# A change to a kernel

A Trainium2 kernel in Tile. Each change is traced through the code before it is run; then its result is given, and at the end why.

## The inputs

From the reference program:

~~~python
D_MODEL = 2048
BATCH = 1
SEQ = 256
DEPTH = 1
NSA_HEADS = 8
NSA_KV_HEADS = 2
NSA_GROUP = NSA_HEADS // NSA_KV_HEADS
HEAD_DIM = 128
NSA_DIM = NSA_HEADS * HEAD_DIM
NSA_KV_DIM = NSA_KV_HEADS * HEAD_DIM
CMP_BLOCK = 32
CMP_STRIDE = 16
SEL_BLOCK = 64
SEL_TOPK = 16
WINDOW = 512
WIN_Q_BLOCK = 128
SEL_Q_BLOCK = 64
ROPE_THETA = 10000.0
FORCE_SCORE = 1e9
DN_HEADS = 8
DN_HEAD_DIM = 128
DN_DIM = DN_HEADS * DN_HEAD_DIM
DN_CHUNK = 64
CONV_K = 4
D_FF = -(-(8 * D_MODEL) // (3 * 256)) * 256
NORM_EPS = 1e-6
NEG_INF = -1e30
IN_SPLITS = (NSA_DIM, 6 * NSA_KV_DIM, 3 * NSA_HEADS, 3 * DN_DIM, DN_DIM, DN_HEADS, DN_HEADS, 2 * D_MODEL)
N_IN = sum(IN_SPLITS)
kernel_name = 'hybrid_nsa_gdn_block'
_drawn_inputs = setup_inputs
def setup_inputs(seed: int = 0) -> dict:
    key = jax.random.key(seed)
    ks = jax.random.split(key, 24)
    def nrm(k, shape, fan_in):
        return jax.random.normal(k, shape, jnp.float32) * fan_in ** -0.5
    def gain(k, shape):
        return 1.0 + 0.02 * jax.random.normal(k, shape, jnp.float32)
    dt = jnp.exp(jax.random.uniform(ks[5], (DEPTH, DN_HEADS), jnp.float32, math.log(1e-3), math.log(1e-1)))
    return {
        'x': jax.random.normal(ks[0], (BATCH, SEQ, D_MODEL), jnp.float32),
        'norm1_w': gain(ks[1], (DEPTH, D_MODEL)),
        'w_in': nrm(ks[2], (DEPTH, D_MODEL, N_IN), D_MODEL),
        'conv_w': nrm(ks[3], (DEPTH, CONV_K, 1, 3 * DN_DIM), CONV_K),
        'a_log': jnp.log(jax.random.uniform(ks[4], (DEPTH, DN_HEADS), jnp.float32, 1.0, 16.0)),
        'dt_bias': dt + jnp.log(-jnp.expm1(-dt)),
        'dn_norm_w': gain(ks[6], (DEPTH, DN_HEAD_DIM)),
        'cmp_pe_k': 0.02 * jax.random.normal(ks[7], (DEPTH, CMP_BLOCK, HEAD_DIM), jnp.float32),
        'cmp_w1_k': nrm(ks[8], (DEPTH, CMP_BLOCK * HEAD_DIM, HEAD_DIM), CMP_BLOCK * HEAD_DIM),
        'cmp_w2_k': nrm(ks[9], (DEPTH, HEAD_DIM, HEAD_DIM), HEAD_DIM),
        'cmp_pe_v': 0.02 * jax.random.normal(ks[10], (DEPTH, CMP_BLOCK, HEAD_DIM), jnp.float32),
        'cmp_w1_v': nrm(ks[11], (DEPTH, CMP_BLOCK * HEAD_DIM, HEAD_DIM), CMP_BLOCK * HEAD_DIM),
        'cmp_w2_v': nrm(ks[12], (DEPTH, HEAD_DIM, HEAD_DIM), HEAD_DIM),
        'w_up_nsa': nrm(ks[13], (DEPTH, NSA_DIM, D_MODEL), NSA_DIM),
        'w_up_dn': nrm(ks[14], (DEPTH, DN_DIM, D_MODEL), DN_DIM),
        'w_o': nrm(ks[15], (DEPTH, D_MODEL, D_MODEL), D_MODEL),
        'norm2_w': gain(ks[16], (DEPTH, D_MODEL)),
        'w_ffn_gate': nrm(ks[17], (DEPTH, D_MODEL, D_FF), D_MODEL),
        'w_ffn_up': nrm(ks[18], (DEPTH, D_MODEL, D_FF), D_MODEL),
        'w_ffn_down': nrm(ks[19], (DEPTH, D_FF, D_MODEL), D_FF),
        'norm_f_w': gain(ks[20], (D_MODEL,)),
    }
def setup_inputs(seed=0):
    import zlib
    import numpy as np
    out = dict(_drawn_inputs(seed))
    spreads = {}
    factors = {'norm1_w': 4.38,
     'dn_norm_w': 8.0,
     'cmp_pe_k': 64.0,
     'cmp_pe_v': 64.0,
     'norm2_w': 13.811,
     'norm_f_w': 8.253}
    for name, (base, spread) in spreads.items():
        noise = np.random.default_rng([zlib.crc32(name.encode()), seed]).standard_normal(out[name].shape)
        drawn = base * np.exp(spread * noise) if base else spread * noise
        out[name] = __import__('jax').numpy.asarray(drawn.astype(out[name].dtype))
    for name, factor in factors.items():
        out[name] = (out[name] * factor).astype(out[name].dtype)
    return out
~~~

## The kernel

This version passes the check below. Parts that the changes do not touch are left out, as marked.

~~~python
import math
from contextlib import ExitStack
import concourse.bass as bass
import concourse.tile as tile
from concourse import mybir
F32 = mybir.dt.float32
F32R = mybir.dt.float32r
I32 = mybir.dt.int32
AF = mybir.ActivationFunctionType
OP = mybir.AluOpType
AX = mybir.AxisListType
P = 128
# ... lines 13 to 15 left out
DFF = 5632
NFG = DFF // 512
SEVEN = (18, 19, 20, 21, 10, 11, 12, 13, 14, 15, 16, 17)
LONE = (2, 4, 6, 8, 10)
WO7 = (0, 2, 4, 6)
EPS = 1e-6
ZW = 4288
XW = (4144, 4112, ZW)
# ... lines 24 to 29 stand in the diff
          ("dnw", 128), ("alog", 8), ("dtb", 8)]
def offsets(table):
    o, d = 0, {}
    for n, w in table:
        d[n] = (o, w)
        o += w
    return d, o
class Arena:
# ... lines 38 to 46 left out
    def alloc(self, shape, segs="m", p=P):
        n = math.prod(shape)
        n = (n + 7) // 8 * 8
        for s in segs:
# ... lines 51 to 53 left out
            for i, (o, m) in enumerate(free):
# ... lines 55 to 58 left out
class Buf:
# ... lines 60 to 68 left out
    def free(self):
        f = self.arena.segs[self.seg][1]
        f.append((self.o, self.n))
# ... lines 72 to 78 left out
class Kern:
# ... lines 80 to 84 left out
    def nm(self, s):
        self.uid += 1
        return f"{s}{self.uid}"
    def add(self, gen, lane=0):
        self.lanes[lane].append(gen)
    def pump(self):
        self.pumps += 1
        for q in self.lanes:
            while q:
                try:
                    next(q[0])
                    break
                except StopIteration:
                    q.pop(0)
    def drain(self):
        while any(self.lanes):
# ... lines 101 to 131 stand in the diff
        hi = self.wp.tile([P, 1024], F32R, tag="hi", bufs=self.NH, name=self.nm("hi"))
        lo = self.wp.tile([P, 1088], F32R, tag="lo", bufs=self.NH, name=self.nm("lo"))
        hv = hi[:, :m * w].rearrange("p (k n) -> p k n", n=w)
        lv = lo[:, o:o + m * w].rearrange("p (k n) -> p k n", n=w)
        with self.tc.high_priority(offset=self.HP):
            nc.scalar.activation(hv, v, AF.Copy)
            nc.vector.tensor_tensor(lv, v, hv.bitcast(F32), op=OP.subtract)
        return hv, lv
    def group(self, srcs, acts, w=512, t_outer=False):
        if t_outer:
            ps = [self.aux("mm")[:], self.aux("mm")[:]]
        else:
            bank = self.pmain.tile([P, 2, 512], F32, tag="mm", name=self.nm("mm"))
            ps = [bank[:, t, :] for t in range(2)]
        n = len(srcs)
        tail = []
        for c, src in enumerate(srcs):
            rv = self.load(src, w)
            for h in range(2):
                hv, lv = self.split(rv[h], w)
                parts = []
                for k in range(2):
                    i = c * 4 + h * 2 + k
                    parts.append((w, acts(i), hv, lv, k, i == 0, i == 4 * n - 1))
                if t_outer and 2 * c + h >= 2 * n - 3:
                    tail += parts
                else:
                    for part in parts:
                        for t in range(2):
                            self.nat_mm(ps[t], t, *part)
                self.pump()
        for t in range(2):
            for part in tail:
                self.nat_mm(ps[t], t, *part)
        return ps
# ... lines 167 to 190 stand in the diff
        for ps in self.chunks_t(srcs, acts):
            pass
        if out is None:
            return ps
        self.nc.scalar.activation(out, ps, AF.Copy)
        return out
    def chunks_t(self, srcs, acts):
        nc = self.nc
        ps = self.pmain.tile([P, 2, 512], F32, tag="mm", name=self.nm("mm"))[:, :, 0:256]
        n = len(srcs)
        for c, src in enumerate(srcs):
            rv = self.load(src, 256, nk=8)
            for h in range(2):
                hv, lv = self.split(rv[h], 256, 16 * self.nudge)
                self.nudge = False
                for p in range(3):
                    for k in range(4):
                        a = acts(c * 8 + h * 4 + k)
                        for f in range(2):
                            nc.tensor.matmul(ps[:, f], (hv, hv, lv)[p][:, k, f * P:f * P + P], a[:, p % 2, :],
                                             start=c + h + p + k == 0, stop=c == n - 1 and h + p + k == 6,
                                             skip_group_check=True)
                self.pump()
            yield ps
# ... lines 215 to 220 left out
    def hilo2(self, hi, lo, v):
        self.pin(self.nc.scalar.activation(hi, v, AF.Copy))
        self.nc.vector.tensor_tensor(lo, v, hi.bitcast(F32), op=OP.subtract)
    def nat_mm(self, ps, t, w, a, hv, lv, k, begin, last):
        nc = self.nc
        o = ps[:, :w]
        sl = slice(t * P, (t + 1) * P)
        nc.tensor.matmul(o, a[:, 0, sl], hv[:, k, :], start=begin, stop=False)
        nc.tensor.matmul(o, a[:, 0, sl], lv[:, k, :], start=False, stop=False)
        nc.tensor.matmul(o, a[:, 1, sl], hv[:, k, :], start=False, stop=last)
    def small(self, shape, name, dt=F32, bufs=None):
        kw = {} if bufs is None else dict(tag=name, bufs=bufs)
        tl = self.sp.tile([P] + list(shape), dt, name=self.nm(name), **kw)
        return tl
    def rsqrt(self, v, shape, tag):
# ... lines 236 to 239 left out
        for _ in range(3):
# ... lines 241 to 244 left out
    def pin(self, ins):
        return self.tc.keep_in_program_order(ins)
    def aux(self, name="aux"):
        return self.paux.tile([P, 512], F32, tag="aux", bufs=3, name=self.nm(name))
# ... lines 249 to 254 left out
    def dn_small(self, ab):
        nc, V = self.nc, self.nc.vector
# ... lines 257 to 259 left out
        T = lambda n: self.small(sh, n)
        x, ax, e, den, s, z, q, r, g = [T("dn" + c) for c in "xaedszqrg"]
        eb = T("eb")
        nc.scalar.activation(eb[:], b, AF.Exp, scale=-1.0)
        V.tensor_scalar(eb[:], eb[:], 1.0, None, op0=OP.add)
        self.beta = T("beta")
# ... lines 266 to 270 left out
        nc.scalar.activation(e[:], ax[:], AF.Exp, scale=-1.0)
# ... lines 272 to 283 left out
        for _ in range(7):
# ... lines 285 to 287 left out
        self.gc = T("gc")
        self.egc = T("egc")
# ... lines 290 to 301 left out
        self.brk = T("brk")
        yield
        for _ in range(3):
# ... lines 305 to 313 left out
        for _ in range(6):
            yield
        order = [(t, hg) for t in range(2) for hg in range(2)]
        for i in range(len(order) + 1):
            if i < len(order):
# ... lines 319 to 321 left out
                if t == 0:
                    self.pin(V.tensor_tensor(self.kd[:, hs], E[:, :, 127], self.gc[:, 0, hs], op=OP.subtract))
                for j in range(4):
                    h = hg * 4 + j
                    self.pin(V.tensor_scalar(E[:, j, :], E[:, j, :], self.gc[:, t, h:h + 1], 0.0, op0=OP.subtract, op1=OP.min))
# ... lines 327 to 335 left out
        V = self.nc.vector
# ... lines 337 to 341 left out
    def conv_taps(self, pre, cT, feat0):
        nc, V = self.nc, self.nc.vector
        cw = self.sm["cw"]
        for f in range(4):
            o = (feat0 + f) * 4
            self.pin(nc.scalar.activation(cT[:, f, :], pre[:, f, 0:256], AF.Copy, scale=cw[:, o:o + 1]))
# ... lines 348 to 355 left out
    def prep_k(self, pre, cT, hg):
        nc, V = self.nc, self.nc.vector
# ... lines 358 to 361 left out
        for t in range(2):
# ... lines 363 to 366 left out
            sq = self.ar.alloc([4, 128], "zyxm")
            nc.scalar.activation(sq.ap, bv, AF.Square)
            V.tensor_reduce(ss[:, t, :], sq.ap, axis=AX.X, op=OP.add)
            sq.free()
            banks.append(bv)
# ... lines 372 to 385 left out
        for _ in range(3):
# ... lines 387 to 400 left out
        nc, V = self.nc, self.nc.vector
# ... lines 402 to 446 left out
        for _ in range(2):
# ... lines 448 to 455 left out
        for _ in range(6):
            yield
    def prep_v(self, pre, cT, hg):
        nc, V = self.nc, self.nc.vector
        yield from self.conv_taps(pre, cT, 16 + hg * 4)
        for _ in range(2):
# ... lines 462 to 472 left out
    def prep_q(self, pre, cT, hg):
        nc, V = self.nc, self.nc.vector
# ... lines 475 to 478 left out
        for t in range(2):
# ... lines 480 to 483 left out
            sq = self.ar.alloc([4, 128], "zyxm")
# ... lines 485 to 491 left out
        for _ in range(3):
# ... lines 493 to 502 left out
        for _ in range(2):
            yield
    def dn_main(self):
        nc, V = self.nc, self.nc.vector
# ... lines 507 to 621 left out
    def dn_norm(self, o, t, hg):
        nc, V = self.nc, self.nc.vector
        hs = slice(hg * 4, hg * 4 + 4)
        sq = self.ar.alloc([4, 128], "xwm")
# ... lines 626 to 638 left out
        nc, V = self.nc, self.nc.vector
# ... lines 640 to 649 left out
        nc.scalar.activation(oh, bv, AF.Copy, scale=self.dnwc[:])
        V.scalar_tensor_tensor(ol, bv, self.dnwc[:], oh.bitcast(F32), op0=OP.mult, op1=OP.subtract)
        o.free()
    def rope(self, x):
        V = self.nc.vector
        t = self.ar.alloc([2, 256], "my")
        lo, hi = slice(0, 64), slice(64, 128)
        c, s = (self.cs[n].unsqueeze(1).to_broadcast([P, 2, 256]) for n in ("rc", "rs"))
        self.pin(V.tensor_tensor(t[lo], x[hi], s[hi], op=OP.mult))
        self.pin(V.tensor_tensor(t[hi], x[lo], s[lo], op=OP.mult))
        yield
        self.pin(V.tensor_tensor(x.ap, x.ap, c, op=OP.mult))
        self.pin(V.tensor_tensor(x.ap, x.ap, t.ap, op=OP.add))
        t.free()
        yield
    def nsa_kv(self):
        nc, V = self.nc, self.nc.vector
# ... lines 667 to 675 left out
        for kind, n in ((0, "pek"), (1, "pev")):
            nc.scalar.activation(KH[:, kind, 1024:1056], self.sm[n], AF.Copy)
            V.tensor_tensor(KH[:, kind, 1056:1088], self.sm[n], KH[:, kind, 1024:1056].bitcast(F32), op=OP.subtract)
# ... lines 679 to 681 left out
        for x in (kc, ks, kw):
            for i, _ in enumerate(self.rope(x)):
# ... lines 684 to 697 left out
        for kind in range(2):
            bank = self.paux.tile([P, 512], F32, tag="acc", bufs=1, name=self.nm("hid"))
            for u in range(2):
                rv = self.load(self.t["w1"][kind * 2 + u], 512)
                for h in range(2):
                    hv, lv = self.split(rv[h], 512)
                    for k in range(2):
                        for q in range(2):
# ... lines 706 to 708 left out
                            nc.tensor.matmul(bank[:68, :256], lhs, hv[:, k, cs], start=p == 0, stop=False)
                            nc.tensor.matmul(bank[:68, :256], lhs, lv[:, k, cs], start=False, stop=p == 15)
                    for _ in range(3):
# ... lines 712 to 725 left out
            nc.scalar.activation(y[:], y[:], AF.Tanh, scale=math.sqrt(2.0 / math.pi))
# ... lines 727 to 731 left out
            if kind == 0:
                nc.tensor.matmul(bank[:, :30], self.sm["w2k"], y[:], start=True, stop=True)
                bv = bank[:, :30].rearrange("p (h c) -> p h c", h=2)
                hi, lo = zk[:, 0, :, 256:271], zk[:, 1, :, 256:271]
                nc.scalar.activation(hi, bv, AF.Copy)
                V.tensor_tensor(lo, bv, hi.bitcast(F32), op=OP.subtract)
            else:
# ... lines 739 to 745 left out
                nc.scalar.activation(vcs[0:15], bank[:15, :256], AF.Copy)
                nc.scalar.activation(vcs[64:79], bank[:15, :256], AF.Copy)
                V.tensor_tensor(vcs[32:47], bank[:15, :256], vcs[0:15].bitcast(F32), op=OP.subtract)
    def nsa_q(self):
        nc, V = self.nc, self.nc.vector
        ar = self.ar
        sg, zk = self.gat, self.zk
        self.pin(nc.scalar.activation(sg[:], sg[:], AF.Exp, scale=-1.0))
# ... lines 754 to 762 left out
        for i, x in enumerate(self.qT4):
# ... lines 764 to 775 left out
        def scores(t, h):
            kvh, nk, j = h // 4, P * (t + 1), h % 4
# ... lines 778 to 780 left out
            s = ar.alloc([2, nk])
# ... lines 782 to 795 left out
            V.tensor_reduce(mx[:], s.ap, axis=AX.X, op=OP.max)
            V.tensor_scalar(mx[:], mx[:], -SCALE, None, op0=OP.mult)
            for br in range(2):
                nc.scalar.activation(s[:, br, :], s[:, br, :], AF.Exp, scale=SCALE, bias=mx[:, br:br + 1], accum_out=sm[:, br:br + 1])
# ... lines 800 to 804 left out
        def cmp_softmax(t, kvh):
# ... lines 806 to 808 left out
            V.tensor_reduce(mx[:], sv, axis=AX.X, op=OP.max)
            V.tensor_tensor(sv, sv, self.bc(mx[:], 15), op=OP.subtract)
            nc.scalar.activation(sv, sv, AF.Exp, scale=SCALE)
            V.tensor_reduce(mx[:], sv, axis=AX.X, op=OP.add)
# ... lines 813 to 816 left out
            hi = pw[:, :, 0:64].rearrange("p j (a n) -> p j a n", a=2)[:, :, :, 0:15]
            nc.scalar.activation(hi, sv.unsqueeze(2).to_broadcast([P, 4, 2, 15]), AF.Copy)
            V.tensor_tensor(pw[:, :, 64:79], sv, pw[:, :, 0:15].bitcast(F32), op=OP.subtract)
# ... lines 820 to 826 left out
        def transp(t, h, s):
# ... lines 828 to 834 left out
            nc.scalar.activation(pt.ap, bv[:, 0:2 * nb, :], AF.Copy)
            s.free()
            return pt
        def values(t, h, pt):
            kvh, nb, j = h // 4, t + 1, h % 4
            if j == 0:
                self.ob = self.paux.tile([P, 512], F32, tag="acc", bufs=1, name=self.nm("oacc"))
# ... lines 842 to 848 left out
        def cmp_values(t, kvh):
# ... lines 850 to 856 left out
            nc.scalar.activation(oh, ov, AF.Copy)
            V.tensor_tensor(ol, ov, oh.bitcast(F32), op=OP.subtract)
        heads = [(t, h) for t in range(2) for h in range(8)]
        ss, pts = {}, {}
        for i in range(len(heads) + 5):
# ... lines 862 to 880 left out
            for _ in range(2):
# ... lines 882 to 884 left out
    def build(self):
        ctx, tc, nc, t = self.ctx, self.tc, self.nc, self.t
        V = nc.vector
        self.NH = 3
        self.nudge = False
        self.HP = 600
        self.wp = ctx.enter_context(tc.tile_pool(name="wp", bufs=3))
# ... lines 892 to 896 left out
        self.pmain = ctx.enter_context(tc.tile_pool(name="pmain", bufs=2, space=bass.MemoryType.PSUM))
        self.paux = ctx.enter_context(tc.tile_pool(name="paux", bufs=1, space=bass.MemoryType.PSUM))
        co, cn = offsets(CONSTS)
        so, sn = offsets(SMALLS)
        kept = self.cp.tile([P, 128], F32, name="ident"), self.cp.tile([P, 16], F32, name="n2t")
        loads = []
        self.ones = self.cp.tile([P, 8], F32, name="ones")
        nc.gpsimd.memset(self.ones[:], 1.0)
# ... lines 905 to 913 stand in the diff
        ap_ = actx.enter_context(tc.tile_pool(name="arena", bufs=1))
        self.ar = Arena()
        main = ap_.tile([P, MAIN], F32, name="main")
        views = []
        for n, (table, total), keep in (("consts", (co, cn), kept[0]), ("smalls", (so, sn), kept[1])):
            k = keep.shape[1]
            rest = ap_.tile([P, total - k], F32, name=n)
            loads += [(keep[:], t[n][:, 0:k]), (rest[:], t[n][:, k:])]
            views.append({m: rest[:, o - k:o - k + w] if o else keep[:] for m, (o, w) in table.items()})
# ... lines 923 to 930 left out
        self.ar.add("z", zs_, ZW)
        self.ar.add("w", ws_, 4096)
        self.dn_done = False
        self.odn = self.onsa = None
        self.kT, self.kdn, self.vb, self.qT, self.attnT = {}, {}, {}, {}, {}
        self.cq = self.small([2, 8], "cq")
        xT = self.ar.alloc([16, 256], "x")
        sq = self.ar.alloc([4, 4, 256], "y")
# ... lines 939 to 953 stand in the diff
                        kt = 4 * c + k
                        nw = n1[:, kt:kt + 1]
# ... lines 956 to 962 stand in the diff
            V.tensor_scalar(v[:], ss, 1.0 / D, EPS, op0=OP.mult, op1=OP.add)
            r = self.rsqrt(v[:], [2], name)
            return r
        def row_bcast(r, name):
            bank = self.aux(name)
            for tt in range(2):
                self.pin(nc.tensor.matmul(bank[:, tt * P:(tt + 1) * P], r[:, tt:tt + 1].to_broadcast([P, P]), self.cs["ident"], start=True, stop=True))
# ... lines 970 to 976 left out
        def evac_zab(g, ps):
            w = ZAB_W[g]
            o = 40 if g == 0 else 0
            z0 = sum(ZAB_W[:g]) + o - 40
            for tt in range(2):
                if g == 0:
                    V.tensor_scalar(ab[:, tt, :], ps[tt][:, 0:16], rstd1[:, tt:tt + 1], None, op0=OP.mult)
# ... lines 984 to 998 stand in the diff
            bank = self.aux("ssx")
            for tt in range(2):
                self.pin(nc.tensor.matmul(bank[:, tt:tt + 1], s1[:, tt * P:(tt + 1) * P], self.ones[:, 0:1], start=True, stop=True))
            v = norm_factor(bank[:, 0:2], "r1")
            V.tensor_copy(rstd1[:], v[:])
            xT.free()
            sq.free()
            evac_zab(0, ps[0])
            yield
            evac_zab(1, ps[1])
# ... lines 1009 to 1013 left out
        ps = self.pair(zab[:2], hact, ZAB_W, first)
        self.add(rms1(ps))
        ps = self.group(zab[2], hact, ZAB_W[2])
        evac_zab(2, ps)
# ... lines 1018 to 1038 left out
        unitsw = [([wo(n, g, c) for c in range(2)], scrW[n, i]) for n in range(2) for i, g in enumerate(WO7)]
        def differ(b):
            self.pin(V.tensor_tensor(b[:, 0], b[:, 2], b[:, 0], op=OP.subtract))
            self.pin(V.tensor_tensor(b[:, 2], b[:, 3], b[:, 2], op=OP.subtract))
            yield
            self.pin(V.tensor_tensor(b[:, 3], b[:, 3], b[:, 0], op=OP.subtract))
            self.pin(V.tensor_tensor(b[:, 1], b[:, 1], b[:, 3], op=OP.subtract))
            yield
        def ahead(rounds, segs):
            for begin, units in rounds:
                while self.pumps < begin:
                    yield
                bufs = self.ar.alloc([len(units), 4, 512], segs)
                for j, (srcs, _) in enumerate(units):
                    for c in range(2):
                        self.pin(nc.scalar.dma_start(bufs[:, j, 2 * c:2 * c + 2], srcs[c]))
                    yield
                    yield
                for _ in range(2):
                    yield
                for j in range(len(units)):
                    yield from differ(bufs[:, j])
                for j, (_, dst) in enumerate(units):
                    yield
                    self.pin(nc.scalar.dma_start(dst, bufs[:, j]))
                for _ in range(3):
                    yield
                bufs.free()
        self.add(ahead([(112, unitsw[1:3]), (131, unitsw[4:6])], "m"), 3)
        self.add(ahead([(101, unitsw[0:1]), (112, unitsw[3:4])], "w"), 4)
        self.kvT = [nsaT(g) for g in range(4)]
        self.add(self.nsa_kv(), 1)
        ps = self.group([t["nsav"][c] for c in range(4)], hact)
        self.vn = [self.ar.alloc([512]) for _ in range(2)]
        for tt in range(2):
            nc.scalar.activation(self.vn[tt].ap, ps[tt], AF.Copy, scale=rstd1[:, tt:tt + 1])
# ... lines 1075 to 1078 left out
        for g in range(16):
# ... lines 1080 to 1082 left out
            mg.append(m)
        self.drain()
        v7 = lambda w: w.rearrange("p (m n) -> p m n", n=P)
        temp = lambda n: pb.tile([P, 512], F32, tag="tmp", bufs=4, name=self.nm(n))[:]
        def sums(blk, s):
            a11, a21, a12, a22 = blk
            V.tensor_tensor(s[0], a21, a22, op=OP.add)
            V.tensor_tensor(s[2], a11, a21, op=OP.subtract)
            V.tensor_tensor(s[1], s[0], a11, op=OP.subtract)
            V.tensor_tensor(s[3], a12, s[1], op=OP.subtract)
        def parts(hi, lo, v):
            nc.scalar.activation(hi, v, AF.Copy)
            V.tensor_tensor(lo, v, hi.bitcast(F32), op=OP.subtract)
        def blocks(hi, lo):
            return [hi[:, m] for m in range(7)], [lo[:, m] for m in range(7)]
        def one_left(v, cuts, s=None):
# ... lines 1099 to 1102 left out
            (hi, lo), put = cuts
            put(hi, lo, 0, 2, z1[:, :, 0])
            put(hi, lo, 2, 3, z1[:, 1, 1].unsqueeze(1))
            yield
            put(hi, lo, 3, 7, s)
            yield
        def put(hi, lo, m0, m1, v):
            parts(hi[:, m0:m1], lo[:, m0:m1], v)
        def staged(b, units, lead):
            for _ in range(lead):
                yield
            for srcs, dst in units:
                for c in range(2):
                    self.pin(nc.scalar.dma_start(b[:, 2 * c:2 * c + 2], srcs[c]))
                for _ in range(6):
# ... lines 1118 to 1121 left out
                for _ in range(3):
# ... lines 1123 to 1127 left out
        def halved(v, own=None, keep=lambda i: i):
            m = v.shape[1]
            if own is not None:
                hi, lo = own[:, 0:1024], own[:, 1024:2048]
            else:
                hi = self.wp.tile([P, 1024], F32R, tag="hi", bufs=self.NH, name=self.nm("hi"))
                lo = self.wp.tile([P, 1088], F32R, tag="lo", bufs=self.NH, name=self.nm("lo"))
            hv = hi[:, :m * 512].rearrange("p (k n) -> p k n", n=512)
            lv = lo[:, :m * 512].rearrange("p (k n) -> p k n", n=512)
            with tc.high_priority(offset=self.HP):
                keep(nc.scalar.activation(hv, v, AF.Copy))
                keep(V.tensor_tensor(lv, v, hv.bitcast(F32), op=OP.subtract))
            return hv, lv
        def chunk(*srcs):
            rv = self.raw()[:].rearrange("p (k n) -> p k n", n=512)
            k = 0
            for src in srcs:
                m = src.shape[1]
                nc.sync.dma_start(rv[:, k:k + m], src)
                k += m
            return rv[:, 0:k]
        def banks(acc, prod):
            begun = set()
            def products(*items, last=()):
                hv, lv = items[0][3]
                for bank, ahi, alo, _, k in items:
                    nc.tensor.matmul(bank, ahi, hv[:, k, :], start=id(bank) not in begun, stop=False)
                    nc.tensor.matmul(bank, alo, hv[:, k, :], start=False, stop=False)
                    begun.add(id(bank))
                for i, (bank, ahi, _, _, k) in enumerate(items):
                    end = any(b is bank for b in last) and all(it[0] is not bank for it in items[i + 1:])
                    nc.tensor.matmul(bank, ahi, lv[:, k, :], start=False, stop=end)
# ... lines 1160 to 1162 left out
            def seven(src, scr, factors, end, wide):
                p1, p5, p6, p7 = prod
                hi, lo = factors
                F = lambda bank, m, w, k: (bank, hi[m], lo[m], w, k)
                w = halved(chunk(src[0]))
                products(F(p1, 0, w, 0), F(acc[0], 1, w, 1), last=(p1,) if end else ())
                self.pump()
                yield
                w = halved(chunk(src[1][:, 1:2], scr[:, 1:2]))
                products(F(acc[1], 6, w, 0), F(acc[2], 2, w, 1))
                self.pump()
# ... lines 1174 to 1177 left out
                def whole():
                    w = halved(chunk(scr[:, 0:4:2]))
                    products(F(p5, 3, w, 0), F(p7, 5, w, 1), last=(p5, p7) if end else ())
                    self.pump()
                for part in (whole, short) if wide else (short, whole):
                    part()
                    yield
            return four, seven
        def early(prod, ys):
            p1, p5, p6, p7 = prod
            u, v, w = temp("u"), temp("v"), temp("w")
            nc.scalar.activation(u, p1, AF.Copy)
# ... lines 1190 to 1222 left out
        def merged(g):
# ... lines 1224 to 1228 left out
            for _ in one_left(v.rearrange("p a b -> p (a b)"), (leftw[WO7.index(g)], put), s.ap):
# ... lines 1230 to 1241 left out
        pb = ctx.enter_context(tc.tile_pool(name="pb", bufs=1, reuse_waits="tile"))
# ... lines 1243 to 1248 left out
        hh = self.four(pb, "h2", "h2", 48, 48)
# ... lines 1250 to 1272 left out
        def later(n, *steps):
            for wait, c in steps:
                for _ in range(wait):
# ... lines 1276 to 1424 left out
        def lefts():
# ... lines 1426 to 1449 left out
            hi, zl, yr = v7(ct_[:, 7168:8064]), v7(z2[:, 3584:4224]), v7(yl[:, 3584:3840])
            left[11] = [hi[:, m] for m in range(7)], [zl[:, m] for m in range(5)] + [yr[:, m] for m in range(2)]
            def put9(hi, lo, m0, m1, v):
                for a, b in ((m0, min(m1, 5)), (max(m0, 5), m1)):
                    if a < b:
                        parts(hi[:, a:b], zl[:, a:b] if b <= 5 else yr[:, a - 5:b - 5], v[:, a - m0:b - m0])
            yield from one_left(own[2], ((hi, None), put9))
# ... lines 1457 to 1460 left out
        def scaled(tt, q, eng, by, weighted=True):
# ... lines 1462 to 1464 left out
            elif eng is nc.scalar:
                self.pin(nc.scalar.activation(y, y, AF.Copy, scale=rf[tt][:]))
# ... lines 1467 to 1469 left out
        b1 = self.pmain.tile([P, 2, 512], F32, tag="mm", name=self.nm("mm"))
        one = [b1[:, 0, :], b1[:, 1, :], self.aux("mm")[:], self.aux("mm")[:]]
        b2 = self.pmain.tile([P, 2, 512], F32, tag="mm", name=self.nm("mm"))
        two = [b2[:, 0, :], b2[:, 1, :], self.aux("mm")[:], self.paux.tile([P, 512], F32, tag="acc", bufs=1, name="mmx")[:]]
        self.add(lefts())
        for p in range(2):
            acc, prod = (one, two) if p == 0 else (two, one)
            def last_half(q, w):
                a, sl = fa[q // 2], slice(P, 2 * P)
                hv, lv = w
                for j, bank in enumerate((acc[3], prod[0])):
                    o, cs = bank[:, 256 * j:256 * j + 256], slice(256 * j, 256 * j + 256)
                    for k in range(2):
                        kk = q % 2 * 2 + k
                        nc.tensor.matmul(o, a[:, 0, kk, sl], hv[:, k, cs], start=j == 1 and k == 0, stop=False)
                        nc.tensor.matmul(o, a[:, 0, kk, sl], lv[:, k, cs], start=False, stop=False)
                        nc.tensor.matmul(o, a[:, 1, kk, sl], hv[:, k, cs], start=False, stop=k == 1)
# ... lines 1487 to 1491 left out
            def plain_unit(q):
                for c in range(2):
                    src = chunk(wd(p, plain[q], c))
                    four_of(q, c, halved(src), last=q == NP - 1)
                    if q or c:
                        self.pump()
# ... lines 1498 to 1522 left out
            def weigh_wf():
                for c in range(2):
                    g = 2 * p + c
                    nc.scalar.activation(wf[g], wf[g], AF.Copy, scale=-0.5)
            if p == 0:
# ... lines 1528 to 1535 left out
                for tt in range(2):
                    for c in range(2):
                        y = ys[2 * tt + c]
                        sv, part = sst[:, tt:tt + 1], ssf[:, tt, c:c + 1]
                        V.tensor_tensor(y, acc[2 * tt + c], y, op=OP.add)
                        nc.scalar.activation(junk, y, AF.Square, scale=D ** -0.5, accum_out=part)
                        V.tensor_scalar(sv, part, sv if c else EPS, None, op0=OP.add)
                ys0 = ys
                def weighted():
                    for _ in range(6):
# ... lines 1546 to 1563 left out
            pin(nc.scalar.activation(u, p1, AF.Copy))
# ... lines 1565 to 1580 left out
            def square(i, g, cols=slice(0, 512)):
                part = ssf[:, i // 2, g:g + 1]
                pin(nc.scalar.activation(junk[:, cols], ys[i][:, cols], AF.Square, scale=D ** -0.5, accum_out=part))
                return part
            def more(tt, part):
                sv = sst[:, tt:tt + 1]
                pin(V.tensor_scalar(sv, part, sv, None, op0=OP.add))
            def factor(tt, part):
                sv = sst[:, tt:tt + 1]
                root = self.small([1], f"root{tt}")
                pin(nc.scalar.activation(root[:], part, AF.Sqrt, bias=sv))
                rf[tt] = r = self.small([1], f"rf{tt}")
                more(tt, part)
# ... lines 1594 to 1610 left out
            part = square(0, 0)
            more(0, part)
            part = square(1, 1)
            pin(V.tensor_tensor(ys[3], u, ys[3], op=OP.add))
            pin(V.tensor_tensor(ys[2], u, ys[2], op=OP.add))
            factor(0, part)
# ... lines 1617 to 1623 left out
            part = square(3, 0, a)
# ... lines 1625 to 1627 left out
            more(1, part)
            part = square(3, 1, b)
            factor(1, part)
# ... lines 1631 to 1634 left out
def host_consts(np):
    f = np.float32
    i = np.arange(P)
    ident = np.eye(P, dtype=f)
    utri = (i[:, None] <= i[None, :]).astype(f)
    offmask = (i[:, None] // 32 < i[None, :] // 32).astype(f)
    cm = np.where(i[None, :] <= i[:, None], 0.0, NEG).astype(f)
    sel = np.zeros((P, 2, 2, 15), f)
# ... lines 1643 to 1648 left out
    sel = sel.reshape(P, 60)
    tok = i[:, None, None] + P * np.arange(2)[None, :, None]
    end = np.arange(15)[None, None, :] * 16 + 31
    cmpm = np.where(end <= tok, 0.0, NEG).astype(f).reshape(P, 30)
    anyv = (tok[:, :, 0] >= 31).astype(f)
    inv = f(1.0) / (10000.0 ** (np.arange(0, P, 2) / P)).astype(f)
    ang = (np.arange(S, dtype=f)[:, None] * inv[None, :]).astype(f)
    cos, sin = np.cos(ang).astype(f), np.sin(ang).astype(f)
    rc = np.concatenate([cos, cos], axis=1).T
    rs = np.concatenate([sin, -sin], axis=1).T
    d = dict(ident=ident, utri=utri, offmask=offmask, cm=cm, sel=sel, cmpm=cmpm, anyv=anyv, rc=rc, rs=rs)
    return np.ascontiguousarray(np.concatenate([d[n] for n, _ in CONSTS], axis=1))
def pack(inp):
    import numpy as np
    C = np.ascontiguousarray
    def tiles(w, width):
        K, N = w.shape
        n, nk = N // width, 8 if width == 256 else 4
        c = K // (nk * P)
        return C(w.reshape(c, nk, P, n, width).transpose(3, 0, 2, 1, 4)).reshape(n * c, P, nk, width)
    x = np.asarray(inp["x"])[0]
    w = np.asarray(inp["w_in"])[0]
    g = lambda n: np.asarray(inp[n])[0]
    out = {}
    out["xT"] = C(x.T.reshape(16, P, S).transpose(1, 0, 2))
    out["x"] = C(x.reshape(2, P, D).transpose(1, 0, 2))
    zab = np.concatenate([w[:, 6680:6696], w[:, 2560:2584], w[:, 5656:6680]], axis=1)
    c0 = 0
    for i, n in enumerate(ZAB_W):
        out[f"zab{i}"] = tiles(zab[:, c0:c0 + n], n)
        c0 += n
    out["wdn"] = tiles(np.concatenate([w[:, 3608:5656], w[:, 2584:3608]], axis=1), 256)
    kv = [w[:, 1024 + 256 * i:1280 + 256 * i] for i in range(6)]
    out["nsa"] = tiles(np.concatenate([kv[0], kv[1], kv[2], kv[4], w[:, 0:1024]], axis=1), 256)
    out["nsav"] = tiles(np.concatenate([kv[3], kv[5]], axis=1), 512)
    out["wmg"] = tiles(np.concatenate([w[:, 8744:10792], w[:, 6696:8744]], axis=1), 256)
# ... lines 1685 to 1687 left out
    fg = tiles(g("w_ffn_gate"), 256).reshape(2 * NFG, 1, 2, P, 8, 256)
    fu = tiles(g("w_ffn_up"), 256).reshape(2 * NFG, 1, 2, P, 8, 256)
    out["wfg"] = np.concatenate([fg, fu], axis=1).reshape(NFG * 8, P, 8, 256)
    out["wd"] = tiles(g("w_ffn_down"), 512)
    w1 = [g("cmp_w1_k"), g("cmp_w1_v")]
    out["w1"] = C(np.stack([a.reshape(2, 2, 8, P, P).transpose(1, 3, 2, 0, 4) for a in w1]).reshape(4, P, 4, 512))
    rep = lambda v: np.broadcast_to(v[None, :], (P, v.shape[0]))
    d = dict(
        cw=g("conv_w")[:, 0, :].reshape(4, 24, P).transpose(2, 1, 0).reshape(P, 96),
# ... lines 1697 to 1703 stand in the diff
    return out
def kernel(**inputs):
    import numpy as np
    import concourse.bacc as bacc
    from concourse.bass_utils import run_bass_kernel_spmd
    nc = bacc.Bacc("TRN2", target_bir_lowering=False, num_devices=1)
    arrays, aps = {}, {}
    for name, a in pack(inputs).items():
# ... lines 1712 to 1717 left out
    return r.results[0]["out_y"].reshape(1, S, D)
~~~

## The check

Each version is built for the chip and then run in the instruction-level simulator with its race detector on. The run must end, and the outputs must be finite and agree with the reference within bounds. A version can fail by a data race, a semaphore race, a deadlock, NaN or inf, wrong values, a read of memory that it has not written, or a refusal by the build. The simulator fills memory that was never written with NaN and refuses most reads of bytes that still belong to an earlier tile. Tile gives a tile its slot at its first write; tiles of one tag take their slots in the order in which the code first writes them, while other ready work may be reordered; a deadlock over slots is found when the kernel is built.

## Change 1, to the kernel above

~~~diff
--- before.py
+++ after.py
@@ -24,6 +24,7 @@
 NEG = -1e30
 SCALE = 128 ** -0.5
 ZAB_W = [354, 354, 356]
+LEAD = 272 + ZAB_W[0] + ZAB_W[1]
 CONSTS = [("ident", 128), ("utri", 128), ("offmask", 128), ("cm", 128), ("sel", 60), ("cmpm", 30),
           ("anyv", 2), ("rc", 256), ("rs", 256)]
 SMALLS = [("n2", 16), ("cw", 96), ("pek", 32), ("pev", 32), ("w2k", 128), ("w2v", 128),
@@ -101,31 +102,48 @@
             self.pump()
     def raw(self):
         return self.wp.tile([P, 1024], F32, tag="raw", bufs=6, name=self.nm("raw"))
-    def load(self, src, w, nk=4, parts=None):
+    def load(self, src, w, nk=4):
         nc = self.nc
         m = nk // 2
         rv = [self.raw()[:, :m * w].rearrange("p (k n) -> p k n", n=w) for _ in range(2)]
-        if parts:
-            for i, (k0, k1) in enumerate(parts):
-                self.on_load(k0, k1)
-                h = k0 // m
-                (nc.scalar if i < 2 else nc.sync).dma_start(rv[h][:, k0 - m * h:k1 - m * h, :], src[:, k0:k1, :])
-        else:
-            for h in range(2):
-                nc.sync.dma_start(rv[h], src[:, m * h:m * h + m, :])
+        for h in range(2):
+            nc.sync.dma_start(rv[h], src[:, m * h:m * h + m, :])
         return rv
-    def split_one(self, rv, w, h, ahead):
+    def lead(self, src, ps, ws, acts, n1, prep):
         nc = self.nc
-        hi = self.wp.tile([P, 1024], F32R, tag="hi", bufs=self.NH, name=self.nm("hi"))
-        lo = self.wp.tile([P, 1088], F32R, tag="lo", bufs=self.NH, name=self.nm("lo"))
-        hv = hi[:, :2 * w].rearrange("p (k n) -> p k n", n=w)
-        lv = lo[:, :2 * w].rearrange("p (k n) -> p k n", n=w)
-        with self.tc.high_priority(offset=self.HP):
-            for k in range(2):
-                self.pin(nc.scalar.activation(hv[:, k, :], rv[h][:, k, :], AF.Copy))
-                ahead(2 * h + k)
-                self.pin(nc.vector.tensor_tensor(lv[:, k, :], rv[h][:, k, :], hv[:, k, :].bitcast(F32), op=OP.subtract))
-        return hv, lv
+        at = (0, 16, 272, 272 + ws[0], LEAD)
+        raws = []
+        for k in range(4):
+            r = self.raw()
+            for o, e in ((0, at[3]), (at[3], LEAD)) if k == 0 else ((16, LEAD),):
+                nc.sync.dma_start(r[:, o:e], src[k][:, o:e])
+            raws.append(r)
+        halves = {}
+        for k in range(4):
+            r = raws[k]
+            n, x = r[:, 0:16] if k == 0 else n1[:], r[:, 16:272]
+            if k % 2 == 0:
+                for g in range(2):
+                    halves[g] = [self.wp.tile([P, c], F32R, tag=v, bufs=self.NH, name=self.nm(v))[:, :2 * ws[g]].rearrange("p (k n) -> p k n", n=ws[g])
+                                 for v, c in (("hi", 1024), ("lo", 1088))]
+            with self.tc.high_priority(offset=self.HP):
+                if k:
+                    prep(k, n, x)
+                for g in range(2):
+                    w = r[:, at[2 + g]:at[3 + g]]
+                    hi, lo = (v[:, k % 2] for v in halves[g])
+                    self.pin(nc.scalar.activation(hi, w, AF.Copy))
+                    if k == 0 and g == 0:
+                        prep(k, n, x)
+                        self.pin(nc.scalar.activation(n1[:], n, AF.Copy))
+                    self.pin(nc.vector.tensor_tensor(lo, w, hi.bitcast(F32), op=OP.subtract))
+            a = acts(k)
+            for g in range(2):
+                for p in range(3):
+                    for t in range(2):
+                        nc.tensor.matmul(ps[g][t][:, :ws[g]], a[:, p == 1, t * P:(t + 1) * P], halves[g][p // 2][:, k % 2], start=k + p == 0, stop=False)
+                if k % 2:
+                    self.pump()
     def split(self, v, w, o=0):
         nc = self.nc
         m = v.shape[1]
@@ -167,24 +185,22 @@
     def pair(self, srcs, acts, ws, first):
         bank = self.pmain.tile([P, 2, 512], F32, tag="mm", name=self.nm("mm"))
         ps = [[self.aux("mm")[:], self.aux("mm")[:]], [bank[:, t, :] for t in range(2)]]
+        self.lead(first.src, ps, ws, acts, first.n1, first.prep0)
         n = len(srcs[0])
-        for c in range(n):
+        for c in range(1, n):
             for g in range(2):
-                w, lead = ws[g], c == 0 and g == 0
-                rv = self.load(srcs[g][c], w, parts=[(0, 1), (1, 2), (2, 4)] if lead else None)
-                if g == (c == 0) and c + 1 < n:
-                    first.load(c + 1)
+                w = ws[g]
+                if g == 0:
+                    first.load(c)
+                rv = self.load(srcs[g][c], w)
                 for h in range(2):
-                    if lead:
-                        hv, lv = self.split_one(rv, w, h, first.prep0)
-                    else:
-                        if g == 0:
-                            first.prep(c, h)
-                        hv, lv = self.split(rv[h], w)
+                    if g == 0:
+                        first.prep(c, h)
+                    hv, lv = self.split(rv[h], w)
                     for k in range(2):
                         i = c * 4 + h * 2 + k
                         for t in range(2):
-                            self.nat_mm(ps[g][t], t, w, acts(i), hv, lv, k, i == 0, i == 4 * n - 1)
+                            self.nat_mm(ps[g][t], t, w, acts(i), hv, lv, k, False, i == 4 * n - 1)
                     self.pump()
         return ps
     def group_t(self, srcs, acts, out=None):
@@ -905,9 +921,8 @@
         warm = self.cp.tile([P, 8], F32, name="warm")
         nc.scalar.activation(warm[:], self.ones[:], AF.Copy)
         n1 = self.cp.tile([P, 16], F32, name="n1t")
-        nc.sync.dma_start(n1[:], t["n1"])
         idle = self.aux("idle")
-        for _ in range(9):
+        for _ in range(7):
             self.pin(nc.tensor.matmul(idle[:, :128], self.ones[:, 0:1].to_broadcast([P, P]), self.ones[:, 1:2].to_broadcast([P, P]), start=True, stop=True))
         actx = ExitStack()
         MAIN = 12288
@@ -939,15 +954,16 @@
         self.cp.tile([P, 72], F32, name="pad")
         hh = self.four(self.hp, "a", "hh", 16, 0)
         class First:
+            src = t["lead"]
             def load(_, c):
-                if c:
-                    nc.sync.dma_start(xT[:, 4 * c:4 * c + 4, :], t["xT"][:, 4 * c:4 * c + 4, :])
-            def part(_, k0, k1):
-                nc.sync.dma_start(xT[:, k0:k1, :], t["xT"][:, k0:k1, :])
-            def prep0(_, k):
-                nw, hi, lo = n1[:, k:k + 1], hh[0][:, 0, k, :], hh[0][:, 1, k, :]
-                self.pin(V.tensor_scalar(hi, xT[:, k, :], nw, None, op0=OP.mult))
-                self.pin(V.scalar_tensor_tensor(lo, xT[:, k, :], nw, hi.bitcast(F32), op0=OP.mult, op1=OP.subtract))
+                nc.sync.dma_start(xT[:, 4 * c:4 * c + 4, :], t["xT"][:, 4 * c:4 * c + 4, :])
+            def prep0(_, k, n, x):
+                nw, hi, lo = n[:, k:k + 1], hh[0][:, 0, k, :], hh[0][:, 1, k, :]
+                if k:
+                    self.pin(nc.scalar.activation(hi, x, AF.Copy, scale=nw))
+                else:
+                    self.pin(V.tensor_scalar(hi, x, nw, None, op0=OP.mult))
+                self.pin(V.scalar_tensor_tensor(lo, x, nw, hi.bitcast(F32), op0=OP.mult, op1=OP.subtract))
             def prep(_, c, h):
                 with tc.high_priority(offset=self.HP):
                     for k in (2 * h, 2 * h + 1):
@@ -956,7 +972,7 @@
                         nc.scalar.activation(hh[c][:, 0, k, :], xT[:, kt, :], AF.Copy, scale=nw)
                         V.scalar_tensor_tensor(hh[c][:, 1, k, :], xT[:, kt, :], nw, hh[c][:, 0, k, :].bitcast(F32), op0=OP.mult, op1=OP.subtract)
         first = First()
-        self.on_load = first.part
+        first.n1 = n1
         hact = lambda k: hh[k // 4][:, :, k % 4, :]
         def norm_factor(ss, name):
             v = self.small([2], name + "v")
@@ -984,15 +1000,17 @@
                     V.tensor_scalar(self.gat[:, tt, :], ps[tt][:, 16:40], rstd1[:, tt:tt + 1], None, op0=OP.mult)
                 nc.scalar.activation(self.zs[:, tt, z0:z0 + w - o], ps[tt][:, o:w], AF.Silu, scale=rstd1[:, tt:tt + 1])
         def squares():
-            for c in range(4):
+            for i in range(4):
                 for _ in range(3):
                     yield
-                if c == 2:
+                if i == 2:
+                    first.load(0)
                     for dst, src in loads:
                         self.pin(nc.sync.dma_start(dst, src))
-                self.pin(nc.scalar.activation(sq[:, c], xT[:, 4 * c:4 * c + 4, :], AF.Square))
-                if c:
-                    V.tensor_tensor(sq[:, 0], sq[:, 0], sq[:, c], op=OP.add)
+                c = (i + 1) % 4
+                self.pin(nc.scalar.activation(sq[:, i], xT[:, 4 * c:4 * c + 4, :], AF.Square))
+                if i:
+                    V.tensor_tensor(sq[:, 0], sq[:, 0], sq[:, i], op=OP.add)
         def rms1(ps):
             s1 = sq[:, 1, 0, :]
             V.tensor_reduce(s1, sq[:, 0].rearrange("p k n -> p n k"), axis=AX.X, op=OP.add)
@@ -1697,7 +1715,8 @@
         n2=g("norm2_w").reshape(16, P).T,
         pek=g("cmp_pe_k").T, pev=g("cmp_pe_v").T, w2k=g("cmp_w2_k"), w2v=g("cmp_w2_v"),
         dnw=rep(g("dn_norm_w")), alog=rep(g("a_log")), dtb=rep(g("dt_bias")))
-    out["n1"] = C(g("norm1_w").reshape(16, P).T)
+    n1 = g("norm1_w").reshape(16, P).T
+    out["lead"] = C(np.stack([np.concatenate([n1, out["xT"][:, k], out["zab0"][0][:, k], out["zab1"][0][:, k]], axis=1) for k in range(4)]))
     out["smalls"] = C(np.concatenate([d[n] for n, _ in SMALLS], axis=1))
     out["consts"] = host_consts(np)
     out["wf"] = C(rep(np.asarray(inp["norm_f_w"])))
~~~

### Trace

1. The diff, in order.
 - `LEAD = 272 + ZAB_W[0] + ZAB_W[1]`: a constant.
 - `load` loses `parts`; `split_one` goes; `lead` arrives. It takes 4 `raw` tiles, 4 `hi` and 4 `lo` tiles, and writes `n1` and the banks in `ps`.
 - `pair` runs `lead` for chunk 0 and loops c = 1..3, with `first.load(c)` at g = 0.
 - The DMA into `n1` goes; idle matmuls fall from 9 to 7.
 - `First` gets `src`, loses `part`, and `load` accepts 0; `prep0` takes `n, x`. `first.n1` replaces `self.on_load`.
 - `squares` visits chunks in the order 1, 2, 3, 0 and calls `first.load(0)` at i = 2.
 - `pack` writes `lead` in place of `n1`.

2. Shapes of `lead`. LEAD = 272 + 354 + 354 = 980. In `pack` each row joins 16 columns of n1, 256 of xT, 354 of zab0 and 354 of zab1: 980, stacked 4 deep. `tiles` at width 354 uses nk = 4 and K = 2048, so c = 4; index 0 is chunk 0 and `[:, k]` is K rows 128k to 128k+127. `out["xT"][:, k]` covers the same K rows. Both arrays are built above that line. `at` is (0, 16, 272, 626, 980); the `raw` tile has 1024 columns. For k = 0 the DMAs cover 0:626 and 626:980, for k = 1..3 they cover 16:980. Columns 0:16 stay unwritten for k ≥ 1: are they read? `n = r[:, 0:16] if k == 0 else n1[:]`, so no.

3. Who writes `n1` before its first read? `self.pin(nc.scalar.activation(n1[:], n, AF.Copy))` at k = 0, g = 0. The next reader is `prep(1, n, x)`, written later in the code, and then `First.prep` for c ≥ 1. Tile tracks that dependence across ScalarE and VectorE. ScalarE can take a [P,1] SBUF scale, as the Trainium skill's ScalarE page states, so `scale=nw` is legal.

4. Slots. `raw` has 6 and `lead` uses 4. `hi` and `lo` have `NH` = 3. At k = 0 two of each are first written; k = 1 fills their second halves. At k = 2, g = 0 takes the third slot and g = 1 needs the first back, freed after the k = 1, g = 0 matmuls. Those need only values written at k ≤ 1, which stand earlier in the pinned order of ScalarE and VectorE. No cycle forms. Widths are 708 out of 1024 and 1088.

5. Matmul groups. For each g and t, `start=k + p == 0` holds once, at k = 0, p = 0. The four outputs are two `aux` tiles and the two halves of `bank`, each 512 fp32 wide, so four separate banks. The Trainium skill's PSUM page says a starting matmul clears the bits of its whole bank in the quadrants it writes; no other group is open there. p = 0, 1, 2 give hi·hi, lo·hi, hi·lo, matching `nat_mm`. The later `nat_mm` calls pass `False` for begin and stop at i = 15. `idle` plus two `mm` tiles make the 3 `aux` slots, so that closes too.

6. Now the loads of `xT`. Before the change chunk 0 arrived through `on_load`, and chunk c + 1 through `first.load(c + 1)` ahead of its turn: chunk 1 within c = 0, chunk 2 at the start of c = 1, chunk 3 at the start of c = 2. Now `first.load(c)` stands at the top of c's own trip, g = 0. `first.prep(c, h)` follows it in the same trip, so prep is safe. Is every other reader also after its load?

7. The other reader is `squares`, driven by `pump`. Pumps per trip: in `lead`, `if k % 2: self.pump()` sits in the g loop, so k = 1 gives pumps 1 and 2, k = 3 gives pumps 3 and 4. Each later c gives 2 × 2 = 4: c = 1 pumps 5 to 8, c = 2 pumps 9 to 12, c = 3 pumps 13 to 16. Thus load(1) is written between pumps 4 and 5, load(2) between 8 and 9, load(3) between 12 and 13.

8. `squares` yields three times before each square. Where it heads its lane from the first pump, calls 1 to 3 end at those yields and call 4 emits the i = 0 square, then runs to the next yield. The squares fall at pumps 4, 7, 10, 13.
 - Pump 4: `c = (0 + 1) % 4` = 1 reads `xT[:, 4:8, :]`; load(1) comes afterwards.
 - Pump 7: c = 2 reads `xT[:, 8:12, :]`; load(2) comes after pump 8.
 - Pump 10: `first.load(0)` is written, then c = 3 is read; load(3) comes after pump 12.
 - Pump 13: c = 0, loaded at pump 10, is sound.
 With the old order, c = 0 at pump 4 and c = 1 at pump 7 each followed their loads.

9. Can a line close this? Tile derives dependences from the order in which code is traced. A read traced ahead of the write gets no wait on it; the later DMA is ordered behind the read instead. `lead` writes no `xT` at all: its x stays in `raw`. At pump 4 nothing shown has written any part of `xT`, which `ar.alloc([16, 256], "x")` has just handed out. The line that adds `squares` is left out, in 1009 to 1013. It must precede `rms1`, which reads `sq[:, 0]`, and `ps = self.pair(...)` is directly followed by `self.add(rms1(ps))`, so it is added before `pair`. A hidden delay of three pumps would put the reads at 7, 10, 13 and 16, each after its load; no printed line gives such a delay.

10. The remaining places. Fewer idle matmuls change no value. `split_one` and `on_load` have no other printed caller. `sq[:, i]` is indexed by i both in write and sum, so the total over chunks is unchanged.

11. Weighing: the slots, banks, shapes and `n1` close. The square at pump 4 reads 4 × 256 columns of `xT` ahead of any load, on every schedule, provided the unseen line starts `squares` with `pair`. The forecast is a read of memory that was never written, met in the simulator before the NaN could spread to an output.

Verdict before the run: it reads memory that it has not written, or goes out of bounds (chance of passing: 23 in 100).

### Result

The version read memory that it had not written, or went out of bounds.

~~~text
RuntimeError: Attempt to read data for sbuf tensor xs_99 (id: 14) accessed memory that's uninitialized
~~~

## Trying a fix

Steps 8 and 9 found this fault. The message's `xs_99` is likely the tile behind `xT`, allocated with segs "x"; its number 99 and id 14 name only the tensor. The repair must trace each load before its square, as the old one-chunk lead did.

~~~diff
--- before.py
+++ after.py
@@ -110,5 +110,5 @@
             nc.sync.dma_start(rv[h], src[:, m * h:m * h + m, :])
         return rv
-    def lead(self, src, ps, ws, acts, n1, prep):
+    def lead(self, src, ps, ws, acts, n1, prep, load):
         nc = self.nc
         at = (0, 16, 272, 272 + ws[0], LEAD)
@@ -119,4 +119,5 @@
                 nc.sync.dma_start(r[:, o:e], src[k][:, o:e])
             raws.append(r)
+        load(1)
         halves = {}
         for k in range(4):
@@ -186,11 +187,11 @@
         bank = self.pmain.tile([P, 2, 512], F32, tag="mm", name=self.nm("mm"))
         ps = [[self.aux("mm")[:], self.aux("mm")[:]], [bank[:, t, :] for t in range(2)]]
-        self.lead(first.src, ps, ws, acts, first.n1, first.prep0)
+        self.lead(first.src, ps, ws, acts, first.n1, first.prep0, first.load)
         n = len(srcs[0])
         for c in range(1, n):
             for g in range(2):
                 w = ws[g]
-                if g == 0:
-                    first.load(c)
+                if g == 0 and c + 1 < n:
+                    first.load(c + 1)
                 rv = self.load(srcs[g][c], w)
                 for h in range(2):
~~~

Chunk 1 is now loaded before pump 1, chunk 2 between pumps 4 and 5, chunk 3 between pumps 8 and 9; the reads at pumps 4, 7 and 10 follow, and chunk 0 keeps its load. No slot or space is added, and the packed `lead` DMAs still stand first. The remaining risk is a second fault in the new `lead` or in the left-out lines, hidden so far by this one. Chance of passing: 86 in 100.

The patched version passed the check.

The run confirms that no read of unwritten memory is left under the check; it does not test each hunk alone, and the patched version was not run on a chip. The patch cures the fault: every load of `xT` is now traced before its square. It gives up only the placing of `first.load(c)` in chunk c's own trip. The packed `lead` and the new square order stay, and no other printed place needs mending.

## Why change 1 failed

The rule comes from the code: generators emit their instructions when `pump` advances them, and a read traced ahead of its writer has nothing to wait for. Before the change, chunk 0 was loaded ahead of its square at pump 4, and `first.load(c + 1)` put the loads of chunks 1, 2 and 3 ahead of pumps 3, 5 and 9, while their squares came at pumps 7, 10 and 13.

By the code a chip (not run) would square stale bytes for three chunks and compute a wrong `rstd1`, so the harm is real.

The trace in hindsight. The forecast was right. Step 8 decided it by setting the squares at pumps 4, 7 and 10 against loads after pumps 4, 8 and 12; the counts hold on recount. Steps 8 and 9 rested on left-out lines for where `squares` is added and whether it heads its lane. The failing run is consistent with that placement and excludes a delay of three pumps or more, which would have put every read after its load; shorter delays would still have failed. The patched version passes with the loads traced earlier and the squares left where they were.

To carry over. When a change moves a load within a loop that pumps generators, list by pump count every generator that reads the loaded buffer, and compare each read with the new place of its load, not only the reader in the same trip.
